# A change to a kernel

A Trainium2 kernel in Tile. Each change is traced through the code before it is run; then its result is given, and at the end why.

## The inputs

From the reference program:

~~~python
D_MODEL = 2048
BATCH = 1
SEQ = 1024
DEPTH = 1
GRID_W = 64
CTX_LEN = 256
ROWS_PER_CHUNK = 2
CHUNK = ROWS_PER_CHUNK * GRID_W
D_MIX = D_MODEL
W_A = D_MIX // 2
HEAD_DIM_A = 128
N_HEADS_A = W_A // HEAD_DIM_A
W_B = D_MIX - W_A
S5_CH = 16
S5_GROUPS = W_B // S5_CH
S5_STATE = 64
N_DIR = 2
IN_COLS = 3 * W_A + 2 * W_B
ALPHA = (2.0 * DEPTH) ** 0.25
OUT_INIT_SCALE = (8.0 * DEPTH) ** -0.25
LN_EPS = 1e-6
F32 = jnp.float32
kernel_name = "hybrid_gmlp_s5_parallel_heads_deepnorm"
_first_inputs = setup_inputs
_narrow_inputs = setup_inputs
~~~

The reference program's inputs, by name, type and shape:

~~~text
x: float32 [1, 1024, 2048]
c: float32 [1, 2048]
ctx: float32 [1, 256, 2048]
c_ctx: float32 [2048]
w_ada: float32 [1, 2048, 6144]
b_ada: float32 [1, 6144]
w_in: float32 [1, 2048, 5120]
sgu_ln_g: float32 [1, 1024]
sgu_ln_b: float32 [1, 1024]
w_spatial: float32 [1, 8, 128, 128]
b_spatial: float32 [1, 8, 128]
s5_lam_re: float32 [1, 2, 64, 64]
s5_lam_im: float32 [1, 2, 64, 64]
s5_log_step: float32 [1, 2, 64]
s5_b_re: float32 [1, 2, 64, 64, 16]
s5_b_im: float32 [1, 2, 64, 64, 16]
s5_c_re: float32 [1, 2, 64, 16, 64]
s5_c_im: float32 [1, 2, 64, 16, 64]
s5_d: float32 [1, 1024]
w_glu: float32 [1, 1024, 1024]
b_glu: float32 [1, 1024]
w_out: float32 [1, 2048, 2048]
ln_g: float32 [1, 2048]
ln_b: float32 [1, 2048]
~~~

## The kernel

This version passes the check below. Parts that the changes do not touch are left out, as marked.

~~~python
import math
from contextlib import ExitStack
import numpy as np
import concourse.bass as bass
import concourse.tile as tile
from concourse import mybir
from concourse.masks import make_identity
FT = mybir.dt.float32
FR = mybir.dt.float32r
I32 = mybir.dt.int32
AF = mybir.ActivationFunctionType
OP = mybir.AluOpType
AX = mybir.AxisListType
G = 64
GU = 2
# ... lines 16 to 18 left out
NK = KC + KL
def dap(t, offset, ap):
    return bass.AP(tensor=t.tensor, offset=t.offset + offset, ap=[list(a) for a in ap])
# ... lines 22 to 28 left out
class S5:
    def __init__(self, nc, ins, dram, ident):
        self.nc, self.ins, self.d, self.ident = nc, ins, dram, ident
# ... lines 32 to 54 left out
    def tables(self, pool, psum):
# ... lines 56 to 64 left out
        for _ in range(4):
# ... lines 66 to 86 left out
        sn, sh = s("sn"), s("sh")
        nc.scalar.activation(sn, ra, AF.Sin)
        nc.scalar.activation(sh, ra, AF.Sin, scale=0.5)
# ... lines 90 to 97 left out
        v.scalar_tensor_tensor(q, sh, 2.0, sh, op0=OP.mult, op1=OP.mult)
# ... lines 99 to 108 left out
        for lo, n_, by in ((2, 1, 1), (3, 2, 2), (5, 4, 4)):
            b = [x[:, None, by].to_broadcast([128, n_, 64]) if n_ > 1 else x[:, by:by + 1] for x in (pr, pi)]
            self.cmul(v, pr[:, lo:lo + n_], pi[:, lo:lo + n_], pr[:, 1:1 + n_], pi[:, 1:1 + n_], b[0], b[1],
# ... lines 112 to 135 left out
        def square(r, i):
            v.tensor_mul(a, r, i)
            v.scalar_tensor_tensor(b, i, -2.0, i, op0=OP.mult, op1=OP.mult)
            v.tensor_scalar(r, b, 1.0, None, op0=OP.add)
            v.tensor_scalar(i, a, 2.0, None, op0=OP.mult)
        def unit(r, i):
# ... lines 142 to 144 left out
            v.tensor_scalar(a, a, -0.5, 1.5, op0=OP.mult, op1=OP.add)
            v.tensor_mul(r, r, a)
            v.tensor_mul(i, i, a)
        for _ in range(3):
# ... lines 149 to 163 left out
        tp = tab[:, :, 0:20].rearrange("p g (r i) -> p i r g", r=2)
# ... lines 165 to 168 left out
        v.tensor_copy(tp[0:64, 0:9, 0], pr[0:64])
        v.tensor_copy(tp[64:128, 1:10, 0], pr[64:128, ::-1])
        v.tensor_scalar(tp[0:64, 0:9, 1], pi[0:64], -1.0, None, op0=OP.mult)
        v.tensor_scalar(tp[64:128, 1:10, 1], pi[64:128, ::-1], -1.0, None, op0=OP.mult)
        yield
        for h in range(2):
            gs = slice(32 * h, 32 * h + 32)
            bt = pool.tile([128, 32, 2, 16], FT, name="bt", tag="scr", bufs=2)
            nc.sync.dma_start(bt, ins["b_dp"][:, gs])
            f_ = [x[:, gs].unsqueeze(2).to_broadcast([128, 32, 16]) for x in (fr, fi)]
            w = [x.rearrange("p a g -> p (a g)")[:, 0:512].rearrange("p (g c) -> p g c", c=16) for x in (t1, t2)]
            self.cmul(v, tab[:, gs, 20:36], tab[:, gs, 36:52], f_[0], f_[1], bt[:, :, 0], bt[:, :, 1], w[0], w[1])
            for _ in range(3):
                yield
        nc.sync.dma_start(d["tab"][:, :, 0:FA], tab)
        yr, yi = (pool.tile([128, 16, 64], FT, name=x, tag="scr", bufs=2) for x in ("yr", "yi"))
        def powers(r, i, n_):
# ... lines 186 to 190 left out
            while m < n_:
# ... lines 192 to 195 left out
                bb = [x[:, None].to_broadcast([128, w_, 64]) for x in (er, ei)]
# ... lines 197 to 199 left out
                for _ in range(w_ // 2):
                    yield
        yield from powers(yr, yi, 16)
        yield
        for ri, y in enumerate((yr, yi)):
# ... lines 205 to 209 left out
        yield from powers(yr, yi, 10)
        yield
        for ri, x in enumerate((yr, yi)):
# ... lines 213 to 219 left out
        bc = [x[:, None].to_broadcast([128, 8, 64]) for x in (gr, gi)]
        self.cmul(v, qr, qi, pr[:, :8], pi[:, :8], bc[0], bc[1], t1[:, :8], t2[:, :8])
        yield "sync"
        for ri, qq in enumerate((qr, qi)):
            ps = psum([128, 4, 128])
            for k in range(4):
                nc.tensor.transpose(ps[:, k], qq[:, 2 * k:2 * k + 2].rearrange("p a g -> p (a g)"), self.ident)
            yield
            st = pool.tile([128, 4, 128], FT, name="pft", bufs=2)
            nc.scalar.activation(st, ps, AF.Copy)
            for dd in range(2):
                for a_ in range(2):
# ... lines 232 to 237 left out
                    nc.scalar.dma_start(dap(d["pf"], o, [[256, 64], [st_k, 4], [1, 64]]),
                                        st[a_ * 64:a_ * 64 + 64, :, dd * 64:dd * 64 + 64])
            yield
        yield
    def setup(self, pool, psum):
# ... lines 243 to 245 left out
        for i in range(2):
            b = pool.tile([128, GU, 2, 34], FT, name=f"bblk{i}", bufs=1)
            nc.vector.memset(b, 0.0)
            self.bb.append(b)
# ... lines 250 to 253 left out
        self.st = {}
    def t(self, shape, name, bufs=None):
        return self.pool.tile(shape, FT, name=name, bufs=bufs)
    def load(self, u):
# ... lines 258 to 260 left out
        z = self.st[u] = dict(g0=g0, n=n)
# ... lines 262 to 267 left out
        nc.sync.dma_start(z["pf"][:, :n].rearrange("p g r q -> p (g r q)"),
                          dap(d["pf"], g0 * 256, [[G * 256, 8], [0, 16], [1, n * 256]]))
        nc.sync.dma_start(z["bb"][:, :n].rearrange("p g r q -> p (g r q)"),
                          dap(ins["b_c"], g0 * 256, [[0, 8], [G * 256, 16], [1, n * 256]]))
    def load_u(self, u):
        nc, d = self.nc, self.d
        z = self.st[u]
        g0, n = z["g0"], z["n"]
        z["u"] = self.t([128, GU, NK], "uu")
        nc.sync.dma_start(z["u"][:, :n], dap(d["ub"], g0 * 128 * NK, [[NK, 128], [128 * NK, n], [1, NK]]))
    def make_t(self, u):
        z = self.st[u]
# ... lines 280 to 284 left out
        P = [z["tab"][:, :n, 10 * k:10 * k + 10].unsqueeze(3).to_broadcast([128, n, 10, 16]) for k in range(2)]
        C = [z["c"][:, :n, k][:, :, None].to_broadcast([128, n, 10, 16]) for k in range(2)]
        e.tensor_mul(tr[:, :n], P[0], C[0])
        e.tensor_mul(w[:, :n], P[1], C[1])
        e.tensor_add(tr[:, :n], tr[:, :n], w[:, :n])
        e.tensor_mul(ti[:, :n], P[1], C[0])
        e.tensor_mul(w[:, :n], P[0], C[1])
# ... lines 292 to 296 left out
    def make_e(self, u):
        z = self.st[u]
# ... lines 299 to 303 left out
        X = [z["tab"][:, :n, 53 + 26 * k:63 + 26 * k].unsqueeze(3).to_broadcast([128, n, 10, 16]) for k in range(2)]
        Y = [z["tab"][:, :n, 63 + 26 * k:79 + 26 * k][:, :, None].to_broadcast([128, n, 10, 16]) for k in range(2)]
# ... lines 306 to 311 left out
    def make_w(self, u):
        z = self.st[u]
# ... lines 314 to 326 left out
    def pe_z(self, u):
        nc = self.nc
        z = self.st[u]
        n = z["n"]
        ps = self.psum([128, 512])
        b = z["bblk"]
        for q in range(n):
            o = ps[32 * q:32 * q + 32]
            for k, T in enumerate((z["tr"], z["ti"])):
                nc.tensor.matmul(o[:, 0:160], b[:, q, k, 1:33], T[:, q].rearrange("p i c -> p (i c)"),
                                 start=(k == 0), stop=False, skip_group_check=True)
            for k, T in enumerate((z["tr"], z["ti"])):
                nc.tensor.matmul(o[:, 0:16], b[64:128, q, k, 0:32], T[64:128, q, 9],
                                 start=False, stop=(k == 1), skip_group_check=True)
        z["zps"] = ps
    def evac_z(self, u):
        nc, d = self.nc, self.d
        z = self.st[u]
# ... lines 345 to 347 left out
        ps = z["zps"]
        nc.vector.scalar_tensor_tensor(zs[:R, 0:16], self.eye[:R], self.dsk[:R, u:u + 1], ps[:R, 0:16],
                                       op0=OP.mult, op1=OP.add)
        nc.scalar.activation(zs[:R, 16:160], ps[:R, 16:160], AF.Copy)
        nc.scalar.dma_start(dap(d["z5"], g0 * 32 * 144, [[144, R], [1, 144]]), zs[:R, 0:144])
    def load_k(self, u):
        nc, d = self.nc, self.d
        z = self.st[u]
        n, g0 = z["n"], z["g0"]
        z["k"] = self.t([128, GU, 128], "uk")
        for g in range(n):
            nc.sync.dma_start(z["k"][:, g], dap(d["z5"], (g0 + g) * 32 * 144 + 32, [[16, 8], [288, 16], [1, 128]]))
    def pe_b(self, u):
        nc = self.nc
        z = self.st[u]
        n = z["n"]
        z["b"] = [self.psum([128, GU, NK]) for _ in range(2)]
# ... lines 365 to 367 left out
    def rot(self, u):
        z = self.st[u]
        n = z["n"]
        v = self.nc.vector
        P = z["p"] = [self.t([128, GU, NK], f"p{k}", 1) for k in range(4)]
        br, bi = (x[:, :n] for x in z["b"])
        er, ei = (x[:, :n].rearrange("p g a b -> p g (a b)") for x in (z["er"], z["ei"]))
        p0, p1, p2, p3 = (x[:, :n] for x in P[:4])
# ... lines 376 to 381 left out
    def scan(self, u):
        z = self.st[u]
        n = z["n"]
        v = self.nc.vector
        P = z["p"]
        for src, dst in ((P[0], P[1]), (P[2], P[3])):
            for g in range(n):
                r = z["tab"][:, g, 52:53]
                v.tensor_tensor_scan(dst[0:64, g, 1:160], r[0:64].to_broadcast([64, 159]), src[0:64, g, 0:159],
                                     0.0, op0=OP.mult, op1=OP.add)
                v.tensor_tensor_scan(dst[64:128, g, 128:160], r[64:128].to_broadcast([64, 32]),
                                     src[64:128, g, 31::-1], 0.0, op0=OP.mult, op1=OP.add)
                v.tensor_tensor_scan(dst[64:128, g, 158:31:-1], r[64:128].to_broadcast([64, 127]),
                                     src[64:128, g, 159:32:-1], dst[64:128, g, 159:160], op0=OP.mult, op1=OP.add)
    def back(self, u):
        z = self.st[u]
        n = z["n"]
        v = self.nc.vector
        P = z["p"]
        zr, zi = P[1][:, :n, 32:160], P[3][:, :n, 32:160]
# ... lines 402 to 404 left out
        p1, p3 = P[0][:, :n, 0:128], P[2][:, :n, 0:128]
        v.tensor_mul(sr[:, :n], zr, er)
        v.tensor_mul(p1, zi, ei)
        v.tensor_mul(si[:, :n], zr, ei)
# ... lines 409 to 411 left out
    def pe_y(self, u):
        nc = self.nc
        z = self.st[u]
        n = z["n"]
        y = z["y"] = self.psum([128, GU, 128])
        for g in range(n):
            nc.tensor.matmul(y[:, g], z["k"][:, g], z["u"][:, g, KC:NK], start=True, stop=False)
            for T, S in ((z["tr"], z["sr"]), (z["ti"], z["si"])):
                nc.tensor.matmul(y[:, g], T[:, g, 1:9].rearrange("p i c -> p (i c)"), S[:, g], start=False,
                                 stop=T is z["ti"])
    def evac_y(self, u):
        nc, d = self.nc, self.d
        z = self.st.pop(u)
# ... lines 425 to 427 left out
        for g in range(n):
            nc.scalar.dma_start(dap(d["y5"], (g0 + g) * 16384, [[128, 8], [1024, 16], [1, 128]]), ys[:, g])
def s5_host(i):
# ... lines 431 to 445 left out
    for q in range(GU):
        d2[32 * q + 1:32 * q + 33:2] = dk.reshape(NU, GU, 16)[:, q].T
# ... lines 448 to 450 left out
D = 2048
SEQ, CTX = 1024, 256
ALPHA = float(2.0 ** 0.25)
EPS = 1e-6
class Meter:
    def __init__(self, clock, name, engine):
        self._c, self._n, self._e = clock, name, engine
    def __getattr__(self, op):
# ... lines 459 to 461 left out
        def g(*args, **kw):
# ... lines 463 to 465 left out
            for d in out.shape[1:]:
                n *= d
            c = self._c
            if self._n == "pe":
                src = args[2] if len(args) > 2 and op == "matmul" else args[1]
                rate = 0.42 if src.dtype == FR else (1.7 if op == "matmul" else 0.85)
                c.pe += max(n, 64) * rate * (0.5 if out.shape[0] < 64 else 1.0)
            elif self._n == "dve":
                c.dve = max(c.dve, c.pe) + (n + 90) / 0.96
            elif self._n == "pool":
# ... lines 476 to 479 left out
        return g
class Clock:
    pe = dve = pool = act = 0.0
class Metered:
    def __init__(self, nc):
        self.clock = c = Clock()
        self._nc = nc
        self.vector, self.scalar = Meter(c, "dve", nc.vector), Meter(c, "act", nc.scalar)
        self.tensor, self.gpsimd, self.sync = Meter(c, "pe", nc.tensor), Meter(c, "pool", nc.gpsimd), nc.sync
    def __getattr__(self, n):
        return getattr(self._nc, n)
class Weights:
    def __init__(self, nc, pool, chunks):
# ... lines 493 to 499 stand in the diff
            self.nc.sync.dma_start(t, self.chunks[self.nl])
            self.nl += 1
    def split_to(self, i):
# ... lines 503 to 510 stand in the diff
            self.ns += 1
    def get(self, i):
        self.split_to(i)
        return self.hl.pop(i)
def build(tc, a, out, scratch):
    nc = Metered(tc.nc)
    ck = nc.clock
    V, S, T, P, SP = nc.vector, nc.scalar, nc.tensor, nc.gpsimd, nc.sync
    es = ExitStack()
    consts = es.enter_context(tc.tile_pool(name="consts", bufs=1))
    slots = es.enter_context(tc.tile_pool(name="slots", bufs=16))
    wpool = es.enter_context(tc.tile_pool(name="wpool", bufs=2))
    pp_es = ExitStack()
    pp = pp_es.enter_context(tc.tile_pool(name="pp", bufs=1, space=bass.MemoryType.PSUM))
# ... lines 525 to 532 stand in the diff
    col0 = {"u": 0, "v": 8, "za": 16, "ub": 24, "zb": 32}
    def add(key, src):
        first[key] = len(chunks)
        chunks.append(src)
    for b in blocks[:2]:
        add((b, 0), a["w_in"][col0[b[0]] + b[1], 0])
    for b in blocks[:2]:
        add((b, 1), a["w_in"][col0[b[0]] + b[1], 1])
    for b in blocks[2:]:
        for c in range(2):
# ... lines 543 to 552 stand in the diff
        W.load_to(i + 2 - held)
        if not held:
            W.split_to(i + 1)
        return r
    tasks = []
    def pump(n=1):
        for _ in range(n):
            for t in list(tasks):
                if next(t, StopIteration) is StopIteration:
                    tasks.remove(t)
    def wait(n):
        for _ in range(n):
            yield
    def until(t):
        while ck.pe < t:
            yield
    def room(ahead=2500):
        while ck.dve > ck.pe + ahead:
            yield
    def start(t):
        if next(t, StopIteration) is not StopIteration:
            tasks.insert(0, t)
    def drain(*ts):
# ... lines 576 to 584 stand in the diff
    SP.dma_start(bada, a["b_mod"])
    vecs = consts.tile([128, 3, 8], FT, name="vecs")
    SP.dma_start(vecs, a["vecs"])
    cc = consts.tile([128, 2, 16], FT, name="cc")
    SP.dma_start(cc, a["cc"])
    sc = consts.tile([128, 2, 16], FT, name="sc")
# ... lines 591 to 604 stand in the diff
        rsqrt(lnw[:, n0:n1, 1], lnw[:, n0:n1, 2], lnw[:, n0:n1, 3])
    pro = ExitStack()
    pro_p = pro.enter_context(tc.tile_pool(name="pro", bufs=1))
    cs = pro_p.tile([128, 16, 32], FT, name="cs")
# ... lines 609 to 618 stand in the diff
        if j < 32:
            ada[j] = pro_p.tile([128, 4, 512], FT, name="ada", bufs=3)
            SP.dma_start(ada[j], a["w_mod"][j // 4, j % 4])
    for j in range(3):
# ... lines 623 to 634 stand in the diff
        if i == 0:
            mvb[s] = bank("sy", 1)
        t = ada.pop(4 * s + i)
        for q in range(4):
            T.matmul(mvb[s][32 * q:32 * q + 32], cs[:, 4 * i + q], t[:, q], start=(i == 0), stop=(i == 3),
                     skip_group_check=True)
        ada_load(4 * s + i + 3)
        if i == 3:
            mvs = mvb[s, 1] = pro_p.tile([128, 512], FT, name="mvs")
            S.activation(mvs, mvb[s], AF.Copy)
    def mods(s):
        mvs = mvb[s, 1]
        pt = bank("ps", 1)
        for b in range(4):
            T.transpose(pt[:, b * 128:b * 128 + 128], mvs[:, b * 128:b * 128 + 128], ident)
        red = ss[:, s]
# ... lines 651 to 678 stand in the diff
        e = bank("ps", 1) if extra else None
        n = 0
        for c in order:
            hi, lo = wget((key, c))
# ... lines 683 to 691 stand in the diff
        return o, e
    vb = [[bank("mm", 4) for _ in range(2)] for _ in range(2)]
    wt0 = {}
    def pro_main(k, b):
        c, kk = divmod(k, 8)
        if kk == 0:
# ... lines 698 to 709 stand in the diff
    for k in range(16):
        s = k // 2
        if k % 2 == 0:
            mods(s)
        if k:
            pro_main(k - 1, 0)
        modulate(k, tp)
        if k:
            pro_main(k - 1, 1)
        if k % 2 == 0 and s < 7:
            norm(s + 1)
        if s < 7:
            for i in range(2):
                matvec(s + 1, 2 * (k % 2) + i)
        if k < 15:
            tp = turn(k + 1)
        if k == 1:
            W.load_to(3)
        if k == 6:
            W.split_to(3)
            W.load_to(5)
    for b in range(2):
        pro_main(15, b)
    pro.close()
    st_es = ExitStack()
    st_p = st_es.enter_context(tc.tile_pool(name="st", bufs=1))
    def v_out(m, o):
        vg = st_p.tile([128, 1024], FT, name="vg", tag="sta")
        for h in range(2):
            S.activation(vg[:, halves[h]], o[h], AF.Gelu)
        vt = st_p.tile([128, 8, 128], FT, name="vt", tag="stb")
        yield from wait(2)
        for h in range(2):
            pt = bank("ps", 1)
            for i in range(4):
                T.transpose(pt[:, i * 128:i * 128 + 128], vg[:, (4 * h + i) * 128:(4 * h + i) * 128 + 128], ident)
            yield
            S.activation(vt[:, 4 * h:4 * h + 4].rearrange("p a b -> p (a b)"), pt, AF.Copy)
            for i in range(4):
                V.bn_stats(stats[:, 4 * h + i, m], vt[:, 4 * h + i])
            yield from wait(2)
        S.dma_start(scratch["v"][m], vt)
    def v_first():
        for b in range(2):
            yield from v_out(b, vb[b])
    vf = v_first()
    next(vf)
    tasks.append(vf)
    cx_es = ExitStack()
    cT_p = cx_es.enter_context(tc.tile_pool(name="cT", bufs=1))
    cT = cT_p.tile([128, 16, 2, 256], FR, name="cT")
    cxT = {k: (cT[:, k, 0], cT[:, k, 1]) for k in range(16)}
    cl_es = ExitStack()
    cl_p = cl_es.enter_context(tc.tile_pool(name="cl", bufs=1))
    cstat = consts.tile([128, 4, 6], FT, name="cstat")
    cw = consts.tile([128, 4], FT, name="cw")
    def ctx_task():
        for t in range(2):
            cl = cl_p.tile([128, 2048], FT, name="cl")
            SP.dma_start(cl, a["ctx"][t * 128:t * 128 + 128])
            yield from wait(3)
            for s in range(4):
                V.bn_stats(cstat[:, s], cl[:, s * 512:s * 512 + 512])
            V.bn_aggr(cw[:, 0:2], cstat)
            rsqrt(cw[:, 1:2], cw[:, 2:3], cw[:, 3:4])
            yield
            V.tensor_scalar(cl, cl, cw[:, 0:1], cw[:, 2:3], op0=OP.subtract, op1=OP.mult)
            yield from wait(4)
            for k0 in range(0, 16, 4):
                tp = bank("sb", 2)
                for q in range(4):
                    k = k0 + q
                    T.transpose(tp[:, q * 128:q * 128 + 128], cl[:, k * 128:k * 128 + 128], ident)
                yield
                for q in range(4):
                    k = k0 + q
                    sh, sl = ss[:, k // 2, k % 2, 1:2], ss[:, k // 2, 2 + k % 2, 1:2]
                    x = tp[:, q * 128:q * 128 + 128]
                    hi, lo = (c[:, t * 128:t * 128 + 128] for c in cxT[k])
                    S.activation(hi, x, AF.Identity, bias=sh, scale=sl)
                    xm = cl_p.tile([128, 128], FT, name="xm", bufs=2)
                    V.tensor_scalar(xm, x, sl, sh, op0=OP.mult, op1=OP.add)
                    V.tensor_sub(lo, xm, hi.bitcast(FT))
# ... lines 793 to 795 left out
    tasks.append(ct)
    for m in (2, 3):
        o, _ = block(("v", m))
        start(v_out(m, o))
    drain(ct)
    cl_es.close()
    us_es = ExitStack()
    us_p = us_es.enter_context(tc.tile_pool(name="us", bufs=2))
    def bias_task():
        for h in range(8):
            ws = us_p.tile([128, 128], FT, name="ws")
            SP.dma_start(ws, a["w_sp"][h])
            bs = us_p.tile([128, 128], FT, name="bs", bufs=1)
            SP.dma_start(bs, dap(a["b_sp"], h * 128, [[0, 128], [1, 128]]))
            yield from wait(4)
            rs = bank("sy", 1)
            T.matmul(rs[:, :128], ones, ws, start=True, stop=True)
            yield from wait(2)
            V.scalar_tensor_tensor(bs, rs[:, :128], vecs[:, 1, h:h + 1], bs, op0=OP.mult, op1=OP.add)
            S.dma_start(scratch["bp"][h], bs)
    def ub_evac(m, o, e):
        us = us_p.tile([128, 8, NK], FT, name="us")
        S.activation(us[:, :, 0:KC].rearrange("p j k -> p k j"), e[:, :256].rearrange("p (k j) -> p k j", j=8), AF.Copy)
        for h in range(2):
            S.activation(us[:, :, KC + 64 * h:KC + 64 * h + 64].rearrange("p j k -> p k j"),
                         o[h].rearrange("p (k j) -> p k j", j=8), AF.Copy)
        for j in range(8):
            S.dma_start(dap(scratch["ub"], (8 * m * 128 + 16 * (7 - j)) * NK, [[128 * NK, 8], [NK, 16], [1, NK]]), us[:, j])
    tasks.append(bias_task())
    for m in range(8):
        o, e = block(("ub", m), extra=cxT)
        ub_evac(m, o, e)
    drain()
    us_es.close()
    cx_es.close()
    s5 = S5(nc, a, scratch, ident)
    def s5_task():
        with tc.tile_pool(name="tab", bufs=1) as tp:
            for t in s5.tables(tp, lambda sh: bank("sb", 2).rearrange("p (a b) -> p a b", a=sh[1])):
                if t == "sync":
                    yield from until(ck.dve + 500)
                else:
                    yield from room(1500)
        sp = s5_es.enter_context(tc.tile_pool(name="s5", bufs=2))
        def psum(shape):
            t = bank("sb", 2) if len(shape) == 3 and shape[2] == NK else bank("sy", 1)
            if len(shape) == 2:
                return t
            n = shape[1] * shape[2]
            return t[:, :n].rearrange("p (a b) -> p a b", a=shape[1])
        s5.setup(sp, psum)
        ready.append(1)
        s5.load(0)
        s5.load_u(0)
        yield from until(ck.pe + 6000)
        s5.make_t(0)
        tt = ck.pool + 1000
# ... lines 853 to 856 left out
        yield from until(tt)
        s5.pe_z(0)
        yield from until(ck.pe + 1500)
        s5.evac_z(0)
        yield from until(ck.act + 1500)
        s5.load_k(0)
        tk = ck.act + 4000
        for u in range(NU + 1):
            more = u + 1 < NU
            if u < NU:
                yield from until(tw)
# ... lines 868 to 873 left out
                yield from room()
                s5.rot(u)
            if u:
                yield from until(max(tb, tk0))
                s5.pe_y(u - 1)
                yield from until(ck.pe + 500)
# ... lines 880 to 883 left out
            yield from room()
            if more:
                s5.make_t(u + 1)
                tt = ck.pool
            s5.scan(u)
            yield from room()
            s5.back(u)
            tb = ck.dve
            if more:
                s5.make_e(u + 1)
                yield from room()
                yield from until(tl)
                s5.make_w(u + 1)
                tw = ck.dve
                yield from until(tt)
                s5.pe_z(u + 1)
                yield from until(ck.pe + 500)
                s5.evac_z(u + 1)
                yield from until(ck.act + 500)
# ... lines 903 to 905 left out
    s5_es = ExitStack()
    s5t = s5_task()
    tasks.append(s5t)
    for m in range(4, 8):
        o, _ = block(("v", m))
        start(v_out(m, o))
    while not ready or len(tasks) > 1:
        ck.pe += 1300
        pump()
    s2_es = ExitStack()
    s2 = s2_es.enter_context(tc.tile_pool(name="s2", bufs=1))
    ln_finish(0, 8)
    hv = {}
    def head_in(h):
        vh = s2.tile([128, 8, 128], FT, name="vh")
        SP.dma_start(vh, scratch["v"][h])
        ws = s2.tile([128, 128], FT, name="wsp")
        SP.dma_start(ws, a["w_sp"][h])
        bp = s2.tile([128, 128], FT, name="bp")
        SP.dma_start(bp, scratch["bp"][h])
        hv[h] = vh, ws, bp
        yield from wait(4)
        for n in range(0, 8, 4):
            for i in range(n, n + 4):
                V.tensor_scalar(vh[:, i], vh[:, i], lnw[:, i, 0:1], lnw[:, i, 2:3], op0=OP.subtract, op1=OP.mult)
            yield
    def head_out(h, ug, zs):
        vh, ws, bp = hv.pop(h)
        yield from wait(2)
        for c in range(2):
            mx = bank("ps", 1)
            for n in range(4):
                T.matmul(mx[:, n * 128:n * 128 + 128], vh[:, 4 * c + n], ws, start=True, stop=True)
            yield
            tm = s2.tile([128, 4, 128], FT, name="tm")
            V.scalar_tensor_tensor(tm, mx.rearrange("p (a b) -> p a b", a=4), vecs[:, 0, h:h + 1],
                                   bp[:, None, :].to_broadcast([128, 4, 128]), op0=OP.mult, op1=OP.add)
            tf = tm.rearrange("p a b -> p (a b)")
            V.tensor_mul(tf, tf, ug[:, halves[c]])
            yield
            V.tensor_mul(ug[:, halves[c]], tf, zs[:, halves[c]])
            yield from wait(3)
        SP.dma_start(scratch["ya"][h], ug)
        if h < 7:
            yield from head_in(h + 1)
    start(head_in(0))
    for h in range(8):
        o, _ = block(("u", h))
        ug = st_p.tile([128, 1024], FT, name="ug", tag="sta")
        for c in range(2):
            S.activation(ug[:, halves[c]], o[c], AF.Gelu)
        o, _ = block(("za", h))
        zs = st_p.tile([128, 1024], FT, name="zs", tag="stb")
        for c in range(2):
            S.activation(zs[:, halves[c]], o[c], AF.Silu)
        ho = head_out(h, ug, zs)
        start(ho)
    def gate_task(gp):
        for c in range(2):
            cols = slice(1024 * c, 1024 * c + 1024)
            acc = gp.tile([128, 1024], FT, name="acc")
            w = {}
            for i in range(18):
                if i < 16:
                    w[i] = gp.tile([128, 1024], FT, name="gw", bufs=3)
                    SP.dma_start(w[i], a["w_gate"][i * 128:i * 128 + 128, cols])
                yield
                if i == 2:
                    V.tensor_scalar(acc, w[0], sc[:, 0, 0:1], None, op0=OP.mult)
                elif i > 2:
                    V.scalar_tensor_tensor(acc, w[i - 2], sc[:, 0, i - 2:i - 1], acc, op0=OP.mult, op1=OP.add)
            br = gp.tile([128, 1024], FT, name="gw", bufs=3)
            SP.dma_start(br[0:1], a["b_gate"][None, cols])
            yield from wait(8)
            for h in halves:
                ps = bank("ps", 1)
                T.matmul(ps, ones, acc[:, h], start=True, stop=True)
                yield
# ... lines 984 to 990 stand in the diff
            yr[k] = p.tile([128, 8, 128], FT, name="yr", tag=("yr", "gw")[k % 2], bufs=3)
            SP.dma_start(yr[k], scratch["y5"][128 * k:128 * k + 128].rearrange("p (j k) -> p j k", j=8))
        for k in range(6):
            load(k)
# ... lines 995 to 1006 stand in the diff
    g1_es = ExitStack()
    g1 = gt = None
    for m in range(8):
        if m == 7:
            drain(s5t)
        if g1 is None and s5t not in tasks:
            s5_es.close()
            g1 = g1_es.enter_context(tc.tile_pool(name="g1", bufs=1))
            gt = gate_task(g1)
            tasks.append(gt)
        if m == 7:
            drain(gt)
            tasks.append(y5_task(g1))
        o, _ = block(("zb", m))
        if m == 0:
            drain(ho)
            s2_es.close()
        zs = st_p.tile([128, 1024], FT, name="szb", tag="stb")
        for c in range(2):
            S.activation(zs[:, halves[c]], o[c], AF.Silu)
        S.dma_start(scratch["sz"][m], zs)
    drain()
    g1_es.close()
    st_es.close()
    pp_es.close()
    pp_es = ExitStack()
# ... lines 1033 to 1041 stand in the diff
        sz = gp.tile([128, 1024], FT, name="sz", bufs=1)
# ... lines 1043 to 1160 stand in the diff
    C = np.ascontiguousarray
    o = s5_host(i)
    o["x"], o["ctx"] = C(i["x"][0]), C(i["ctx"][0])
    o["cc"] = C(np.stack([i["c"][0].reshape(16, 128).T, i["c_ctx"].reshape(16, 128).T], axis=1))
    w = i["w_ada"][0]
    w2 = w[:, :4096].reshape(4, 4, 128, 2, 8, 256)
    o["w_mod"] = C(w2.transpose(4, 0, 2, 1, 3, 5).reshape(8, 4, 128, 4, 512))
    o["w_gate"] = C(w[:, 4096:])
    b = i["b_ada"][0]
    o["b_mod"] = C(b[:4096].reshape(2, 8, 2, 128).transpose(3, 1, 0, 2).reshape(128, 8, 4))
    o["b_gate"] = C(b[4096:])
    o["vecs"] = C(np.stack([i[n][0].reshape(8, 128).T for n in ("sgu_ln_g", "sgu_ln_b", "b_glu")], axis=1))
    o["w_in"] = C(i["w_in"][0].reshape(2, 8, 128, 40, 128).transpose(3, 0, 2, 1, 4).reshape(40, 2, 128, 1024))
    o["w_glu"] = C(i["w_glu"][0].reshape(8, 128, 8, 128).transpose(2, 1, 0, 3).reshape(8, 128, 1024))
    wo = np.roll(i["w_out"][0].reshape(4, 4, 128, 8, 256), -2, axis=0)
    o["w_out"] = C(wo.transpose(3, 0, 2, 1, 4).reshape(8, 4, 128, 1024))
    o["w_sp"] = C(i["w_spatial"][0].transpose(0, 2, 1))
    o["b_sp"] = C(i["b_spatial"][0])
# ... lines 1179 to 1185 stand in the diff
def kernel(**inputs):
    import concourse.bacc as bacc
    from concourse.bass_utils import run_bass_kernel_spmd
    laid = host({k: np.asarray(v) for k, v in inputs.items()})
    nc = bacc.Bacc("TRN2", target_bir_lowering=False, num_devices=1)
    arrays, aps = {}, {}
    for name, arr in laid.items():
        arrays[f"in_{name}_dram"] = arr
        aps[name] = nc.dram_tensor(f"in_{name}_dram", arr.shape, mybir.dt.from_np(arr.dtype), kind="ExternalInput").ap()
    out = nc.dram_tensor("out_0_dram", (1, SEQ, D), FT, kind="ExternalOutput").ap()
    with tile.TileContext(nc) as tc:
        program(nc, tc, aps, out[0])
    r = run_bass_kernel_spmd(nc, [arrays], core_ids=[0])
    return r.results[0]["out_0_dram"]
~~~

## The check

Each version is built for the chip and then run in the instruction-level simulator with its race detector on. The run must end, and the outputs must be finite and agree with the reference within bounds. A version can fail by a data race, a semaphore race, a deadlock, NaN or inf, wrong values, a read of memory that it has not written, or a refusal by the build. The simulator fills memory that was never written with NaN and refuses most reads of bytes that still belong to an earlier tile. Tile gives a tile its slot at its first write; tiles of one tag take their slots in the order in which the code first writes them, while other ready work may be reordered; a deadlock over slots is found when the kernel is built.

## Change 1, to the kernel above

~~~diff
--- before.py
+++ after.py
@@ -493,7 +493,6 @@
         self.nc, self.pool, self.chunks = nc, pool, chunks
         self.raw, self.hl = {}, {}
         self.nl = self.ns = 0
-        self.pool2 = pool
     def load_to(self, i):
         while self.nl <= min(i, len(self.chunks) - 1):
             t = self.raw[self.nl] = self.pool.tile([128, 1024], FT, name="wraw")
@@ -503,8 +502,7 @@
         self.load_to(i)
         while self.ns <= min(i, len(self.chunks) - 1):
             t = self.raw.pop(self.ns)
-            hi = self.pool2.tile([128, 1024], FR, name="whi", bufs=2)
-            lo = self.pool2.tile([128, 1024], FR, name="wlo", bufs=2)
+            hi, lo = self.alloc(self.ns)
             self.nc.scalar.activation(hi, t, AF.Copy)
             self.nc.vector.tensor_sub(lo, t, hi.bitcast(FT))
             self.hl[self.ns] = (hi, lo)
@@ -525,8 +523,11 @@
     es.enter_context(tc.manual_schedule())
     def bank(tag, bufs):
         return pp.tile([128, 512], FT, name=tag, tag=tag, bufs=bufs)
-    def slot(dt, name):
-        return slots.tile([128, 2048], dt, name=name, tag="slot", bufs=16)
+    def slot(dt, name, h):
+        return slots.tile([128, 1024], dt, name=name, tag=f"slot{h}", bufs=16)
+    def parts(name, h):
+        t = slot(FR, name, h)
+        return t[:, 0:512], t[:, 512:1024]
     chunks, first = [], {}
     blocks = ([("v", m) for m in range(4)] + [("ub", m) for m in range(8)] + [("v", m) for m in range(4, 8)]
               + [(n, h) for h in range(8) for n in ("u", "za")] + [("zb", m) for m in range(8)])
@@ -543,10 +544,20 @@
             add((b, c), a["w_in"][col0[b[0]] + b[1], c])
     for m in range(8):
         add(("glu", m), a["w_glu"][m])
-    for n in range(8):
-        for c in range(4):
-            add(("out", n, c), a["w_out"][n, c])
+    for h in range(2):
+        for n in range(8):
+            for c in range(4):
+                add(("out", h, n, c), a["w_out"][n, c])
     W = Weights(nc, wpool, chunks)
+    def walloc(i):
+        if i < 2:
+            p = pro_p
+        elif i < first["out", 1, 7, 0]:
+            p = wpool
+        else:
+            return slot(FR, "whi", 0), slot(FR, "wlo", 0)
+        return [p.tile([128, 1024], FR, name=n, bufs=2) for n in ("whi", "wlo")]
+    W.alloc = walloc
     def wget(key, held=0):
         i = first[key]
         r = W.get(i)
@@ -576,9 +587,9 @@
         while any(t in tasks for t in ts) if ts else tasks:
             ck.pe += 1300
             pump()
-    ident = consts.tile([128, 128], FT, name="ident")
+    io = consts.tile([128, 256], FT, name="io")
+    ident, ones = io[:, 0:128], io[:, 128:256]
     make_identity(tc.nc, ident)
-    ones = consts.tile([128, 128], FT, name="ones")
     V.memset(ones, 1.0)
     ss = consts.tile([128, 8, 4, 2], FT, name="ss")
     bada = consts.tile([128, 8, 4], FT, name="bada")
@@ -591,14 +602,23 @@
     S.activation(sc, cc, AF.Silu)
     stats = consts.tile([128, 8, 8, 6], FT, name="stats")
     lnw = consts.tile([128, 8, 6], FT, name="lnw")
-    def rsqrt(var, r, t):
+    def sqrt(var, t):
         V.tensor_scalar(var, var, EPS, None, op0=OP.add)
         S.activation(t, var, AF.Sqrt)
+    def newton(var, r, t):
         V.reciprocal(r, t)
+        yield
         V.tensor_mul(t, r, r)
+        yield
         V.tensor_mul(t, t, var)
+        yield
         V.tensor_scalar(t, t, -0.5, 1.5, op0=OP.mult, op1=OP.add)
+        yield
         V.tensor_mul(r, r, t)
+    def rsqrt(var, r, t):
+        sqrt(var, t)
+        for _ in newton(var, r, t):
+            pass
     def ln_finish(n0, n1, groups=8):
         for n in range(n0, n1):
             V.bn_aggr(lnw[:, n, 0:2], stats[:, n, :groups])
@@ -609,10 +629,10 @@
     V.memset(cs, 0.0)
     for m in range(2):
         V.tensor_copy(cs[:, :, m], sc[:, m])
-    xn = [slot(FT, "xn").rearrange("p (t c) -> p t c", t=8) for _ in range(8)]
+    xn = [[slot(FT, "xn", h).rearrange("p (t c) -> p t c", t=4) for h in range(2)] for _ in range(8)]
     for t in range(0, 8, 2):
         for s in range(8):
-            SP.dma_start(xn[s][:, t:t + 2],
+            SP.dma_start(xn[s][t // 4][:, t % 4:t % 4 + 2],
                          dap(a["x"], t * 128 * D + s * 256, [[D, 128], [128 * D, 2], [1, 256]]))
     ada = {}
     def ada_load(j):
@@ -623,12 +643,12 @@
         ada_load(j)
     def norm(s):
         for t in range(8):
-            V.tensor_scalar(xn[s][:, t], xn[s][:, t], lnw[:, t, 0:1], lnw[:, t, 2:3],
+            V.tensor_scalar(xn[s][t // 4][:, t % 4], xn[s][t // 4][:, t % 4], lnw[:, t, 0:1], lnw[:, t, 2:3],
                             op0=OP.subtract, op1=OP.mult)
     for t in range(0, 8, 2):
         for tt in (t, t + 1):
             for s in range(8):
-                V.bn_stats(stats[:, tt, s], xn[s][:, tt])
+                V.bn_stats(stats[:, tt, s], xn[s][tt // 4][:, tt % 4])
         ln_finish(t, t + 2)
     mvb = {}
     def matvec(s, i):
@@ -651,28 +671,26 @@
         V.tensor_reduce(red, pt.rearrange("p (b q m) -> p b m q", b=4, q=4)[:, :, 0:2], axis=AX.X, op=OP.add)
         V.tensor_add(red, red, bada[:, s].unsqueeze(2).to_broadcast([128, 4, 2]))
         V.tensor_scalar(ss[:, s, 2:4], ss[:, s, 2:4], 1.0, None, op0=OP.add)
-    xT = {}
+    xT = [{}, {}]
     halves = [slice(0, 512), slice(512, 1024)]
     def turn(k):
         tp = [bank("sb", 2) for _ in range(2)]
         for t in range(8):
             T.transpose(tp[t // 4][:, (t % 4) * 128:(t % 4) * 128 + 128],
-                        xn[k // 2][:, t, (k % 2) * 128:(k % 2) * 128 + 128], ident)
+                        xn[k // 2][t // 4][:, t % 4, (k % 2) * 128:(k % 2) * 128 + 128], ident)
         return tp
     def modulate(k, tp):
-        x = slot(FR, "xT")
-        hi, lo = xT[k] = (x[:, 0:1024], x[:, 1024:2048])
         sh, sl = ss[:, k // 2, k % 2, 0:1], ss[:, k // 2, 2 + k % 2, 0:1]
         for h in range(2):
-            o = halves[h]
-            S.activation(hi[:, o], tp[h], AF.Identity, bias=sh, scale=sl)
+            hi, lo = xT[h][k] = parts("xT", h)
+            S.activation(hi, tp[h], AF.Identity, bias=sh, scale=sl)
             xm = pro_p.tile([128, 512], FT, name="xm", bufs=2)
             V.tensor_scalar(xm, tp[h], sl, sh, op0=OP.mult, op1=OP.add)
-            V.tensor_sub(lo[:, o], xm, hi[:, o].bitcast(FT))
-    def kstep(banks, wt, x, st, en):
+            V.tensor_sub(lo, xm, hi.bitcast(FT))
+    def kstep(banks, wt, k, st, en):
         for p_, (i, j) in enumerate(((0, 0), (0, 1), (1, 0))):
-            for o, cols, xx in banks:
-                T.matmul(o, wt[i], xx(x)[j][:, cols], start=st and p_ == 0, stop=en and p_ == 2,
+            for o, x in banks:
+                T.matmul(o, wt[i], x[k][j], start=st and p_ == 0, stop=en and p_ == 2,
                          skip_group_check=True)
     def block(key, order=(0, 1), extra=None):
         o = [bank("mm", 4) for _ in range(2)]
@@ -683,9 +701,9 @@
             for kk in range(8):
                 k = 8 * c + kk
                 wt = (hi[:, kk * 128:kk * 128 + 128], lo[:, kk * 128:kk * 128 + 128])
-                bs = [(o[h], halves[h], lambda k_: xT[k_]) for h in range(2)]
+                bs = list(zip(o, xT))
                 if extra:
-                    bs.append((e[:, :256], slice(0, 256), lambda k_: extra[k_]))
+                    bs.append((e[:, :256], extra))
                 kstep(bs, wt, k, n == 0, n == 15)
                 n += 1
                 pump()
@@ -698,12 +716,10 @@
             wt0[b] = W.get(first[("v", b), c])
         hi, lo = wt0[b]
         wt = (hi[:, kk * 128:kk * 128 + 128], lo[:, kk * 128:kk * 128 + 128])
-        kstep([(vb[b][h], halves[h], lambda k_: xT[k_]) for h in range(2)], wt, k, k == 0, k == 15)
+        kstep(list(zip(vb[b], xT)), wt, k, k == 0, k == 15)
     W.load_to(1)
     norm(0)
-    W.pool2 = pro_p
     W.split_to(1)
-    W.pool2 = wpool
     for i in range(4):
         matvec(0, i)
     tp = turn(0)
@@ -984,7 +1000,7 @@
                 V.tensor_add(br[0:1, h], ps[0:1], br[0:1, h])
                 yield
             SP.dma_start(scratch["gate"][None, cols], br[0:1])
-    y5 = {}
+    y5 = [{}, {}]
     def y5_task(p):
         yr = {}
         def load(k):
@@ -995,12 +1011,12 @@
             yield
         yield
         for k in range(8):
-            t = slot(FR, "y5")
-            y5[k] = (t[:, 0:1024], t[:, 1024:2048])
             nat = yr[k].rearrange("p j k -> p k j")
-            hi, lo = (x.rearrange("p (k j) -> p k j", j=8) for x in y5[k])
-            S.activation(hi, nat, AF.Copy)
-            V.tensor_sub(lo, nat, hi.bitcast(FT))
+            for h in range(2):
+                y5[h][k] = parts("y5", h)
+                hi, lo = (x.rearrange("p (k j) -> p k j", j=8) for x in y5[h][k])
+                S.activation(hi, nat[:, 64 * h:64 * h + 64], AF.Copy)
+                V.tensor_sub(lo, nat[:, 64 * h:64 * h + 64], hi.bitcast(FT))
             if k + 6 < 8:
                 load(k + 6)
             yield
@@ -1033,9 +1049,12 @@
     pp2 = pp_es.enter_context(tc.tile_pool(name="pp2", bufs=8, space=bass.MemoryType.PSUM))
     def bank2():
         return pp2.tile([128, 512], FT, name="mo")
+    z0_es = ExitStack()
+    z0_p = z0_es.enter_context(tc.tile_pool(name="z0", bufs=2))
+    z0 = z0_p.tile([128, 4, 2048], FT, name="z0", bufs=1)
     g_es = ExitStack()
     gp = g_es.enter_context(tc.tile_pool(name="gp", bufs=2))
-    yT = {}
+    yT = [{}, {}]
     for m in range(8):
         o = [bank2() for _ in range(2)]
         hi, lo = wget(("glu", m))
@@ -1043,118 +1062,144 @@
         SP.dma_start(sz, scratch["sz"][m])
         for k in range(8):
             wt = (hi[:, k * 128:k * 128 + 128], lo[:, k * 128:k * 128 + 128])
-            kstep([(o[h], halves[h], lambda k_: y5[k_]) for h in range(2)], wt, k, k == 0, k == 7)
-            pump()
-        t = slot(FR, "yb")
-        yT[8 + m] = (t[:, 0:1024], t[:, 1024:2048])
+            kstep(list(zip(o, y5)), wt, k, k == 0, k == 7)
         for h in range(2):
-            hh = halves[h]
             sg = gp.tile([128, 512], FT, name="sg")
             S.activation(sg, o[h], AF.Sigmoid, bias=vecs[:, 2, m:m + 1])
-            V.tensor_mul(sg, sg, sz[:, hh])
+            V.tensor_mul(sg, sg, sz[:, halves[h]])
             y = gp.tile([128, 512], FT, name="yy")
-            V.tensor_add(y, y5[m][0][:, hh].bitcast(FT), y5[m][1][:, hh].bitcast(FT))
+            V.tensor_add(y, y5[h][m][0].bitcast(FT), y5[h][m][1].bitcast(FT))
             V.tensor_mul(y, y, sg)
-            S.activation(yT[8 + m][0][:, hh], y, AF.Copy)
-            V.tensor_sub(yT[8 + m][1][:, hh], y, yT[8 + m][0][:, hh].bitcast(FT))
-    yar = []
-    for h in range(8):
-        if h < 3:
-            yar.append(gp.tile([128, 1024], FT, name="yar", tag="yr", bufs=3))
-            SP.dma_start(yar[h], scratch["ya"][h])
-    def ya_split():
-        for h in range(8):
-            t = slot(FR, "ya")
-            yT[h] = (t[:, 0:1024], t[:, 1024:2048])
-            S.activation(yT[h][0], yar[h], AF.Copy)
-            V.tensor_sub(yT[h][1], yar[h], yT[h][0].bitcast(FT))
-            if h + 3 < 8:
-                yar.append(gp.tile([128, 1024], FT, name="yar", tag="yr", bufs=3))
-                SP.dma_start(yar[h + 3], scratch["ya"][h + 3])
-            yield
-    tasks.append(ya_split())
+            hi_, lo_ = yT[h][8 + m] = parts("yb", h)
+            S.activation(hi_, y, AF.Copy)
+            V.tensor_sub(lo_, y, hi_.bitcast(FT))
+        if m % 2:
+            SP.dma_start(z0[:, m // 2], a["x"][m // 2 * 128:m // 2 * 128 + 128])
+    g_es.close()
+    def ya_task(p):
+        for i in range(16):
+            h, m = divmod(i, 8)
+            for j in range(i, i + 5 if i == 0 else min(i + 5, 16)):
+                if j not in yar:
+                    yar[j] = p.tile([128, 512], FT, name="yar", bufs=5)
+                    SP.dma_start(yar[j], scratch["ya"][j % 8][:, halves[j // 8]])
+            if i == 0:
+                yield
+            hi, lo = yT[h][m] = parts("ya", h)
+            S.activation(hi, yar[i], AF.Copy)
+            V.tensor_sub(lo, yar[i], hi.bitcast(FT))
+            yield
+    yar = {}
     def out_mm(oo, k, kk, wt, t, st, en):
+        y = yT[t // 4][k]
         for p_, (i, j) in enumerate(((0, 0), (0, 1), (1, 0))):
-            T.matmul(oo, yT[k][i][:, t * 128:t * 128 + 128], wt[j][:, kk * 256:kk * 256 + 256],
+            T.matmul(oo, y[i][:, t % 4 * 128:t % 4 * 128 + 128], wt[j][:, kk * 256:kk * 256 + 256],
                      start=st and p_ == 0, stop=en and p_ == 2, skip_group_check=True)
-    def residual(p, n, t, nt, ps, xr, gt):
-        z = p.tile([128, 2, 256], FT, name="z")[:, :nt]
-        V.tensor_mul(z, ps, gt[:, None, :].to_broadcast([128, nt, 256]))
-        V.scalar_tensor_tensor(z, xr, ALPHA, z, op0=OP.mult, op1=OP.add)
+    def residual(n, t, z, ps, gt):
+        nt = z.shape[1]
+        V.tensor_mul(ps, ps, gt[:, None, :].to_broadcast([128, nt, 256]))
+        V.scalar_tensor_tensor(z, z, ALPHA, ps, op0=OP.mult, op1=OP.add)
         for i in range(nt):
             V.bn_stats(stats[:, t + i, n], z[:, i])
-        return z
-    def out_block(p, n):
-        o = [bank2() for _ in range(4)]
-        gt = p.tile([128, 256], FT, name="gt", bufs=1)
+    def gate(n):
+        gt = z0_p.tile([128, 256], FT, name="gt")
         SP.dma_start(gt, dap(scratch["gate"], 256 * n, [[0, 128], [1, 256]]))
+        return gt
+    def out_block(h, n, z):
+        o = [bank2() for _ in range(2)]
+        gt = gate(n)
         for c in range(4):
-            wt = wget(("out", n, c))
-            if (n, c) == (6, 3):
-                W.pool2 = p
-                W.split_to(first["out", 7, 2])
-                W.pool2 = wpool
-            for kk in range(4):
-                k = (8 + 4 * c + kk) % 16
-                for t in range(8):
-                    out_mm(o[t // 2][:, (t % 2) * 256:(t % 2) * 256 + 256], k, kk, wt, t,
+            wt = wget(("out", h, n, c))
+            if (h, n, c) == (1, 6, 1):
+                W.split_to(len(chunks) - 1)
+            for i in range(4):
+                for j in range(4):
+                    kk, t = (i, j) if c < 3 else (2 * (i % 2) + j % 2, 2 * (i // 2) + j // 2)
+                    out_mm(o[t // 2][:, (t % 2) * 256:(t % 2) * 256 + 256], (8 + 4 * c + kk) % 16, kk, wt, 4 * h + t,
                            c == 0 and kk == 0 and t % 2 == 0, c == 3 and kk == 3)
                 pump()
-        if n == 6:
-            W.split_to(first["out", 7, 3])
-        for t in range(0, 8, 2):
-            xr = p.tile([128, 2, 256], FT, name="xr")
-            SP.dma_start(xr, dap(a["x"], t * 128 * D + 256 * n, [[D, 128], [128 * D, 2], [1, 256]]))
-            z = residual(p, n, t, 2, o[t // 2].rearrange("p (a b) -> p a b", a=2), xr, gt)
-            P.dma_start(dap(scratch["z"], t * 128 * D + 256 * n, [[D, 128], [128 * D, 2], [1, 256]]), z)
-    out_block(gp, 0)
-    drain()
-    g_es.close()
+                if c == 3 and i % 2:
+                    ps = o[i // 2].rearrange("p (a b) -> p a b", a=2)
+                    z(n, i - 1, ps, gt)
+    yp_es = ExitStack()
+    yp = yp_es.enter_context(tc.tile_pool(name="yp", bufs=1))
+    yt = ya_task(yp)
+    start(yt)
+    for n in range(8):
+        out_block(0, n, lambda n, t, ps, gt: residual(n, t, z0[:, t:t + 2, 256 * n:256 * n + 256], ps, gt))
+        if n == 3:
+            drain(yt)
+            yp_es.close()
     f_es = ExitStack()
-    fp = f_es.enter_context(tc.tile_pool(name="fp", bufs=2))
-    lng = fp.tile([128, 2048], FT, name="lng", bufs=1)
+    fp = f_es.enter_context(tc.tile_pool(name="fp", bufs=1))
+    lng = fp.tile([128, 2048], FT, name="lng")
     SP.dma_start(lng, dap(a["ln_g"], 0, [[0, 128], [1, 2048]]))
-    lnb = fp.tile([128, 2048], FT, name="lnb", bufs=1)
+    lnb = fp.tile([128, 2048], FT, name="lnb")
     SP.dma_start(lnb, dap(a["ln_b"], 0, [[0, 128], [1, 2048]]))
-    for n in range(1, 7):
-        out_block(fp, n)
-    wts = [W.get(first["out", 7, c]) for c in range(4)]
-    gt = fp.tile([128, 256], FT, name="gt", bufs=1)
-    SP.dma_start(gt, dap(scratch["gate"], 256 * 7, [[0, 128], [1, 256]]))
-    H = 896
-    def rows(t):
-        xr = fp.tile([128, 2, 256], FT, name="xr")
-        SP.dma_start(xr[:, 0], a["x"][t * 128:t * 128 + 128, 1792:2048])
-        r = [xr]
+    z1 = []
+    for t in range(4):
+        z1.append([slot(FT, "z1", 0) for _ in range(2)])
         for i in range(2):
-            zr = fp.tile([128, H], FT, name="zr", bufs=3) if i else wpool.tile([128, 1024], FT, name="wraw")[:, :H]
-            SP.dma_start(zr, dap(scratch["z"], t * 128 * D + H * i, [[D, 128], [1, H]]))
-            r.append((zr, slice(H * i, H * i + H)))
-        return r
-    def finish(z, cols, t, pool_add):
+            SP.dma_start(z1[t][i], a["x"][512 + t * 128:640 + t * 128, 1024 * i:1024 * i + 1024])
+    def finish(t, z, cols, on_pool):
         m, r = lnw[:, t, 0:1], lnw[:, t, 2:3]
         V.scalar_tensor_tensor(z, z, m, lng[:, cols], op0=OP.subtract, op1=OP.mult)
-        if pool_add:
+        if on_pool:
             S.activation(z, z, AF.Identity, bias=0.0, scale=r)
             P.tensor_add(z, z, lnb[:, cols])
         else:
             V.scalar_tensor_tensor(z, z, r, lnb[:, cols], op0=OP.mult, op1=OP.add)
-        S.dma_start(out[t * 128:t * 128 + 128, cols], z)
-    nxt = rows(0)
-    for t in range(8):
-        xr, *zr = nxt
-        if t < 7:
-            nxt = rows(t + 1)
+    def ln_task():
+        ln_finish(0, 4)
+        yield
+        for t in range(4):
+            for i in range(2):
+                c = slice(1024 * i, 1024 * i + 1024)
+                finish(t, z0[:, t, c], c, True)
+                yield from wait(4)
+            SP.dma_start(out[t * 128:t * 128 + 128], z0[:, t])
+    def z1_sum(n, t, ps, gt):
+        for i in range(2):
+            z = z1[t + i][n // 4][:, n % 4 * 256:n % 4 * 256 + 256]
+            residual(n, 4 + t + i, z[:, None], ps[:, i:i + 1], gt)
+    lt = ln_task()
+    tasks.append(lt)
+    for n in range(7):
+        out_block(1, n, z1_sum)
+    drain()
+    gt = gate(7)
+    wts = [W.get(first["out", 1, 7, c]) for c in range(4)]
+    H = [slice(0, 1024), slice(1024, 2048)]
+    def var(t):
+        return lnw[:, t, 1:2], lnw[:, t, 2:3], lnw[:, t, 3:4]
+    def last(t, z, between=()):
+        between = iter(between)
+        for i in range(2):
+            finish(t, z[i], H[i], True)
+            next(between, None)
+            SP.dma_start(out[t * 128:t * 128 + 128, H[i]], z[i])
+        for _ in between:
+            pass
+    for t in range(4, 8):
         o = bank2()[:, 0:256]
         for c in range(4):
             for kk in range(4):
                 out_mm(o, (8 + 4 * c + kk) % 16, kk, wts[c], t, c == 0 and kk == 0, c == 3 and kk == 3)
-        z = residual(fp, 7, t, 1, o.rearrange("p (a b) -> p a b", a=1), xr[:, 0:1], gt)
-        ln_finish(t, t + 1)
-        finish(zr[0][0], zr[0][1], t, True)
-        finish(zr[1][0], zr[1][1], t, False)
-        finish(z[:, 0], slice(1792, 2048), t, False)
+        if t == 7:
+            last(6, z1[2])
+        residual(7, t, z1[t - 4][1][:, None, 768:1024], o.rearrange("p (a b) -> p a b", a=1), gt)
+        V.bn_aggr(lnw[:, t, 0:2], stats[:, t])
+        sqrt(*var(t)[::2])
+        if 4 < t < 7:
+            last(t - 1, z1[t - 5], newton(*var(t)))
+        else:
+            list(newton(*var(t)))
+    for i, x, y, p in ((1, 256, 1024, 1), (0, 0, 1024, 0), (1, 0, 256, 0)):
+        c = slice(1024 * i + x, 1024 * i + y)
+        finish(7, z1[3][i][:, x:y], c, p)
+        SP.dma_start(out[896:1024, c], z1[3][i][:, x:y])
     f_es.close()
+    z0_es.close()
     pp_es.close()
     es.close()
 def host(i):
@@ -1179,7 +1224,7 @@
     o["ln_g"], o["ln_b"] = C(i["ln_g"][0]), C(i["ln_b"][0])
     return o
 SCRATCH = dict(gate=(2048,), bp=(8, 128, 128), pf=(8, G, 2, 128), tab=(128, G, F), z5=(G, 16, 2, 144), ub=(G, 128, NK), y5=(1024, 1024),
-               v=(8, 128, 8, 128), ya=(8, 128, 1024), sz=(8, 128, 1024), z=(1024, 2048))
+               v=(8, 128, 8, 128), ya=(8, 128, 1024), sz=(8, 128, 1024))
 def program(nc, tc, aps, out):
     scratch = {n: nc.dram_tensor(f"tmp_{n}", list(s), FT, kind="Internal").ap() for n, s in SCRATCH.items()}
     build(tc, aps, out, scratch)
~~~

### Trace

1. The hunks in order.
- `Weights`: `pool2` goes; `split_to` asks `self.alloc(self.ns)`.
- `slot` becomes two tags, `slot0` and `slot1`, 16 buffers of [128,1024]; `parts` cuts one into 512 columns of hi and lo.
- The `out` chunks are listed twice. `walloc` picks `pro_p`, `wpool` or tag `slot0`.
- `ident` and `ones` become halves of one tile `io`. `rsqrt` is split into `sqrt` and a generator `newton`.
- `xn`, `xT`, `y5` and `yT` are indexed by half h; `kstep` takes (bank, dict) pairs.
- The tail gets resident `z0` (rows 0-511), `ya_task`, two-bank `out_block(h, n, z)`, `z1` in `slot0`, `ln_task` and `last`. Scratch `z` goes.

2. Slots per tag, from the start. `xn` takes 8 and `xT[0..7]` takes 8, making 16. `xT[h][8]` needs `xn[0][h]`, last read by `turn(0)` and `turn(1)`, both traced before `modulate(8)`. `xT[h][15]` needs `xn[7][h]`, last read by `turn(15)`, issued in trip k=14. Nothing waits on later work.

3. Is `y5` given a slot while `xT` is still needed? `y5_task` starts with block ("zb",7), the last `xT` reader. It spends at least two pumps before k=0, and block pumps after each `kstep`. So `y5[h][k]` is written after step k has read `xT[h][k]` on both halves. `yb` (8) then takes the rest. `ya` (8) takes what `y5` leaves after glu m=7. Each tag holds 16.

4. Is `yT[0][0]` defined before it is read? `out_block(0,0)` uses k = 8..15 in c=0,1 and k=0..3 in c=2. `start(yt)` performs the loads; each i then pumps once, so 8 pumps come before c=2 and `yT[0][0..7]` exist. The remaining eight pumps of that block define `yT[1]`. `yar` has 5 buffers: trip i loads i+4, whose buffer is i-1, already read; at i=0 five are loaded. Closed by `range(i, i + 5 ...)`.

5. PSUM groups. In c=0, kk=0, t=0 starts bank 0 on columns 0-255; t=1 follows without start and overwrites columns 256-511, whose bits are clear. t=2 and t=3 do the same in bank 1. As the Trainium skill's PSUM page states, the start clears a whole bank, and here it happens once per bank. In c=3: i=0 has kk 0,1 with t 0,1; i=1 has kk 2,3 with t 0,1; i=2,3 repeat for t 2,3. Each (kk,t) occurs once, and `z(n, i - 1, ps, gt)` at i=1 and i=3 meets finished banks 0 and 1.

6. `residual`: `V.tensor_mul(ps, ps, gt...)` is VectorE with one PSUM input and an fp32 PSUM output, which is legal. The next op has `z` in SBUF and `ps` in PSUM. `z0` is filled at odd m with x rows before use. For `z1_sum`, n=7 is left out; the tail uses `[1][:, None, 768:1024]`, which is n//4=1, n%4=3. Statistics cover groups 0-7 for every row tile.

7. `z1` takes 8 of `slot0` after half 0 finishes: `yT[0]` was last read in `out_block(0,7)`, so all 16 are dying. The weight chunks of ("out",1,7,0..3) take 4×2 = 8 more. 8+8 = 16; it fits.

8. Space in bytes with `fp` open. slots 2·16·4096 = 131072. `wpool` 3·2·4096 = 24576. consts: 1024 (`io`) + 256 + 128 + 96 + 128 + 128 + 1536 + 192 + 96 + 32 = 3616. `z0` pool 32768 + 2·1024 = 34816. `fp` 16384. Sum 210464 against about 212,800, so about 2,300 remain. With `gp` (4096+4096+4096) or `yp` (10240) the sum is smaller.

9. Suspicion: `W.split_to(len(chunks) - 1)` at (1,6,1). `wget` has just loaded through (6,3) and split through (6,2). `load_to` now issues (7,0) into the raw buffer of (6,2); (7,1) needs that of (6,3), whose reader is traced later. Also `whi` for (6,3) needs the buffer of (6,1), whose matmuls come later too. Is this a cycle?

10. Followed per engine. The SP load of (7,1) waits for ACT and DVE on (6,3). ACT on (6,3) waits for PE on (6,1). PE on (6,1) needs only its hi and lo, split during (6,0), `yT`, and banks started at c=0. None of these sits behind the waiting SP, ACT or DVE work. ACT on (7,0) needs raw (7,0), issued on SP before (7,1), and a free `slot0`. Raw (7,2) and (7,3) follow in the same way. `ln_task` has 8 finishes with about 5 pumps each, so it ended blocks earlier. There is no ring of waits, even with each queue in its own order. First writes of each tag keep code order; only PE work has to pass ahead. A builder that held one global order would refuse this; the printed lines do not show what `manual_schedule` does there.

11. The tail. `sqrt(*var(t)[::2])` passes variance and scratch. At t=5, `last(4, z1[0], newton(5))`; row 4's Newton was completed by `list`. At t=6 row 5 is finished, and row 6's Newton is exhausted by `for _ in between`. At t=7 `last(6, z1[2])` comes first, then row 7. The final pieces cover columns 1280-2047, 0-1023 and 1024-1279. Row 7's whole range is written.

12. `ln_task` reads rows 0-3 after all eight n of half 0; `lng` and `lnb` were loaded earlier. `P.tensor_add(z, z, lnb)` has SBUF operands only, so GPSIMD is legal. No reader of scratch `z` remains, and no `pool2` use remains.

13. `y5` halves: `nat[:, 64h:64h+64]` gives 64·8 = 512 columns in (k j) order, the same sequence as columns 512h.. before. `ident` as a view of `io` is a [128,128] slice with unit inner step; the body of `make_identity` is not printed.

14. No certain fault is found. The riskiest place is the over-long split at (1,6,1), where slots are asked for ahead of their releases. It closes because the matmuls on (6,1) depend only on work traced before. The forecast is a pass, with a build-time slot deadlock as the main alternative.

Verdict before the run: it passes the check (chance of passing: 70 in 100).

### Result

The version passed the check.

## Why change 1 passed

A near version deadlocked:

~~~text
DeadlockException: Deadlock detected!
Tile whi_14743 (needed by I-14745, InstActivation from kernel.py::463) is waiting for a slot of tag 'whi' (without tag= or offset=, a tile's tag is its name) of pool 'wpool' (bufs=2); all of that tag's slots are held by whi_14671, whi_14737.
If the tiles on a line above must be live at the same time, raise bufs= for their tag or give some of them another tag.
  line 1234, in kernel: with tile.TileContext(nc) as tc:
~~~

From that version to this one:

~~~diff
--- before.py
+++ after.py
@@ -494,5 +494,4 @@
         self.raw, self.hl = {}, {}
         self.nl = self.ns = 0
-        self.pool2 = pool
     def load_to(self, i):
         while self.nl <= min(i, len(self.chunks) - 1):
@@ -504,6 +503,5 @@
         while self.ns <= min(i, len(self.chunks) - 1):
             t = self.raw.pop(self.ns)
-            hi = self.pool2.tile([128, 1024], FR, name="whi", bufs=2)
-            lo = self.pool2.tile([128, 1024], FR, name="wlo", bufs=2)
+            hi, lo = self.alloc(self.ns)
             self.nc.scalar.activation(hi, t, AF.Copy)
             self.nc.vector.tensor_sub(lo, t, hi.bitcast(FT))
@@ -552,4 +550,13 @@
                 add(("out", h, n, c), a["w_out"][n, c])
     W = Weights(nc, wpool, chunks)
+    def walloc(i):
+        if i < 2:
+            p = pro_p
+        elif i < first["out", 1, 7, 0]:
+            p = wpool
+        else:
+            return slot(FR, "whi", 0), slot(FR, "wlo", 0)
+        return [p.tile([128, 1024], FR, name=n, bufs=2) for n in ("whi", "wlo")]
+    W.alloc = walloc
     def wget(key, held=0):
         i = first[key]
@@ -713,7 +720,5 @@
     W.load_to(1)
     norm(0)
-    W.pool2 = pro_p
     W.split_to(1)
-    W.pool2 = wpool
     for i in range(4):
         matvec(0, i)
@@ -1106,4 +1111,6 @@
         for c in range(4):
             wt = wget(("out", h, n, c))
+            if (h, n, c) == (1, 6, 1):
+                W.split_to(len(chunks) - 1)
             for i in range(4):
                 for j in range(4):
~~~

The tail takes `wts = [W.get(first["out", 1, 7, c]) for c in range(4)]` and each of the four row tiles t = 4..7 multiplies by `wts[0]` to `wts[3]`. All four hi/lo pairs must therefore live together.

In the near version every chunk from the third on came from `wpool` with `bufs=2`. The message shows `whi_14743` waiting while `whi_14671` and `whi_14737` hold both slots. These are likely chunks (7,2), (7,0) and (7,1); the message prints no chunk. At t=4 the third chunk is needed, while the first two are still to be read at t=5, 6 and 7, so neither slot can be freed.

`return slot(FR, "whi", 0), slot(FR, "wlo", 0)` for i from `first["out", 1, 7, 0]` prevents this. Tag `slot0` has 16 buffers: eight `z1` tiles and 4·2 = 8 weight tiles fill it exactly, and `yT[0]` is last read in `out_block(0, 7, …)`. The kernel before the change was protected by `W.pool2 = p`, which drew the second and third pairs, (7,1) and (7,2), from another pool and left only (7,0) and (7,3) to `wpool`.

The rule, from the message and code, is that tiles live together may not outnumber their tag's slots. The early `W.split_to(len(chunks) - 1)` only moves the splits forward; without it the tail would still draw from `slot0` (not run).

On a chip. No chip run of this version is shown, and a pass in the simulator leaves that open.

The trace in hindsight. Step 7 decided it: "8+8 = 16; it fits" is right and covers the tiles on which the near version deadlocked. It did not say that two `wpool` buffers could not hold four live pairs. Step 14 put the main risk at the early split instead; that call runs in the passing version, so steps 9 and 10's doubt about a ring is settled.

Step 10 is false in "about 5 pumps each": `yield from wait(4)` gives 4 per finish, so `ln_task` yields 1 + 8·4 = 33 times, ending in the third block of half 1. Its conclusion holds. Step 10 is also false in "only PE work has to pass ahead": `split_to` calls `load_to` for all chunks first, so the SP load of (7,1) is traced before the ACT and DVE work on (6,3) that frees its raw buffer, and that work must pass ahead of the load too.

The byte total in step 8 recounts to 210464, leaving about 2,300. Step 10 left `manual_schedule` open and step 13 left `make_identity` unprinted; both are settled only for this build.

To carry over. When a change keeps several weight tiles live through a final loop, count them against the buffers of the tag that their allocator picks, together with the other tiles then live in that tag.
